# A change to a kernel

A Trainium2 kernel in raw Bass for eight cores. Each change is traced through the code before it is run; then its result is given, and at the end why.

## The inputs

From the reference program:

~~~python
D_MODEL = 2048
BATCH = 2
SEQ = 4096
DEPTH = 1
DEC_BATCH = 4
DEC_SEQ = 2048
MIX_WIDTH = D_MODEL
ATTN_WIDTH = MIX_WIDTH // 2
FOURIER_WIDTH = MIX_WIDTH - ATTN_WIDTH
HEAD_DIM = 128
N_HEADS = ATTN_WIDTH // HEAD_DIM
N_FOURIER_GROUPS = 4
FOURIER_GROUP_DIM = FOURIER_WIDTH // N_FOURIER_GROUPS
ROPE_THETA = 500000.0
ROPE_DIM = HEAD_DIM // 4
DILATED_PATTERNS = ((128, 1), (512, 4), (2048, 16))
QUERY_BLOCK = 128
RMS_EPS = 1e-6
IN_WIDTH = 4 * ATTN_WIDTH + 2 * FOURIER_WIDTH
def setup_inputs(seed: int = 0) -> dict:
    key = jax.random.key(seed)
    ks = jax.random.split(key, 8)
    nrm = jax.random.normal
    f32 = jnp.float32
    return {
        'x_prompt': nrm(ks[0], (BATCH, SEQ, D_MODEL), f32),
        'x_sample': nrm(ks[1], (DEC_BATCH, DEC_SEQ, D_MODEL), f32),
        'rms_gain': 1.0 + 0.02 * nrm(ks[2], (DEPTH, D_MODEL), f32),
        'w_in': nrm(ks[3], (DEPTH, D_MODEL, IN_WIDTH), f32) * (D_MODEL ** -0.5),
        'q_norm_gain': 1.0 + 0.02 * nrm(ks[4], (DEPTH, HEAD_DIM), f32),
        'k_norm_gain': 1.0 + 0.02 * nrm(ks[5], (DEPTH, HEAD_DIM), f32),
        'w_fourier': nrm(ks[6], (DEPTH, N_FOURIER_GROUPS, FOURIER_GROUP_DIM, FOURIER_GROUP_DIM), f32) * (FOURIER_GROUP_DIM ** -0.5),
        'w_out': nrm(ks[7], (DEPTH, MIX_WIDTH, D_MODEL), f32) * (MIX_WIDTH ** -0.5),
    }
~~~

## The kernel

This version passes the check below. Parts that the changes do not touch are left out, as marked.

~~~python
import math
from contextlib import ExitStack
import numpy as np
import ml_dtypes
import concourse.bass as bass
import concourse.mybir as mybir
from concourse.bass_utils import run_bass_kernel_spmd
F32 = mybir.dt.float32
BF16 = mybir.dt.bfloat16
AF = mybir.ActivationFunctionType
ALU = mybir.AluOpType
NT = 2048
DM = 2048
EPS = 1e-6
ATT_SCALE = 128 ** -0.5
BF = ml_dtypes.bfloat16
NXQ = 6
NW = 5
# ... lines 19 to 37 stand in the diff
X_SQUARES = {X_FROM[b] + i: 8 * b + 2 * i for b in X_FROM for i in range(4)}
X_ROOT = {X_FROM[b] + 4: b for b in X_FROM}
X_LOADS = {0: [(1, 2), (1, 3), (2, 0), (2, 1)], 8: [(2, 2), (2, 3), (3, 0), (3, 1)],
# ... lines 41 to 43 left out
class Item:
    def __init__(self, unit, sub, where, b):
        self.unit = unit
        self.kind, self.idx, _ = UNITS[unit]
        self.where, self.b = where, b
        self.own = where == "own"
# ... lines 50 to 55 stand in the diff
        if u < 4 or wheres == ("oth",):
            if i == 0:
                items += [Item(u + j, sub, wheres[0], b) for b in range(4) for j in range(4) for sub in range(2)]
        else:
            items += [Item(u, sub, where, b) for sub in range(2) for where in wheres
                      for b in range(N_TOKEN_BLOCKS[where])]
    n_act = n_dve = n_qk = n_ot = 0
    ot_stores = [0] * NO
    seen = set()
    for n, it in enumerate(items):
        it.n = n
        it.first = it.unit not in seen
# ... lines 68 to 85 left out
ITEMS, OT_STORES, N_EV = make_items()
N_QK = sum(it.qk for it in ITEMS)
FIRST_QK = min(it.n for it in ITEMS if it.qk)
AFTER_QK = max(it.n for it in ITEMS if it.qk) + 5
FIRST_U_OWN = min(it.n for it in ITEMS if it.kind == "u" and it.own)
QK_FREED = [it.freed[1] for it in ITEMS if it.qk]
def group_after(it):
# ... lines 93 to 103 stand in the diff
N_BLOCKS = 24
N_GROUPS = 8
MASK_ROW = "LLLLRRRRLabababR"
MASK_SECOND = {"LabR": 128 * len(MASK_ROW), "abab": 128 * len(MASK_ROW) + 512}
MASK_COLS = 128 * len(MASK_ROW) + 1024
def score_blocks():
# ... lines 110 to 112 left out
    for g, d, residues, j0 in parts:
        nq = 16 // d
        for parity in range(2):
            pieces, kinds = [], ""
            for n, r in enumerate(residues):
                js = range(j0, j0 + 4) if d < 16 else [0]
                for i in range(nq + 1):
# ... lines 120 to 124 left out
                    c0 = 128 * (mine[0] - j0) + 128 * n
# ... lines 126 to 128 left out
            blocks.append(dict(group=g, d=d, r=residues[0], pieces=pieces, first=parity == 0 and d < 16,
                               last=parity == 1 and d != 4,
                               mask=MASK_SECOND[kinds] if d == 4 else 128 * MASK_ROW.index(kinds)))
    return blocks
def columns(t, p):
    c0, ncol = p["c0"], p["ncol"]
    if p["d"] == 4:
        return t[:].rearrange("p (j m) -> p j m", j=4)[:, :, c0 // 4:(c0 + ncol) // 4]
    return t[:, c0:c0 + ncol]
def queries(q, q16, p):
# ... lines 139 to 141 left out
    if p["d"] == 16:
        return q16[:, q0:q0 + ncol]
# ... lines 144 to 153 stand in the diff
SLICES = [(1, 2, 16, 16), (1025, 2, 16, 16), (0, 4, 0, 8), (2, 4, 8, 8)]
NG = 4
def build(debug=False):
    nc = bass.Bass("TRN2", target_bir_lowering=False)
    def D(name, shape, dt, kind="ExternalInput"):
        return nc.dram_tensor(name, shape, dt, kind=kind).ap()
    x_own = D("x_own", [NT, DM], F32)
    x_t = D("x_t", [N_XB, 4, 128, 2048], F32)
    rms_g = D("rms_g", [128, 16], F32)
    w_in = D("w_in", [24, 128, 4096], F32)
    qg = D("qg", [128, 1], F32)
    kg = D("kg", [128, 1], F32)
    w_f = D("w_f", [4, 256, 256], F32)
    w_out = D("w_out", [DM, DM], F32)
    ident_d = D("ident", [128, 128], BF16)
    ones_d = D("ones", [128, 128], BF16)
    onesf_d = D("onesf", [128, 128], F32)
    pswap_d = D("pswap", [128, 128], BF16)
    rope_d = D("rope", [2, 32, 1024 + NT], F32)
    masks_d = D("masks", [128, MASK_COLS], BF16)
    dft_d = D("dft", [128, 48, 512], BF16)
    csm_d = D("csm", [128, 4, 2, 256], BF16)
# ... lines 176 to 182 stand in the diff
    UOS = D("UOS", [8, 128, NT], BF16, kind="Internal")
    US = D("US", [32, 128, 1024], BF16, kind="Internal")
    with ExitStack() as st:
        sem = lambda name: st.enter_context(nc.semaphore(name))
        def SB(stack, name, shape, dt):
            return stack.enter_context(nc.sbuf_tensor("sb_" + name, shape, dt))
        def PS(stack, name, shape, dt):
            return stack.enter_context(nc.psum_tensor("ps_" + name, shape, dt))
        def SBn(stack, name, n, shape, dt):
            return [SB(stack, "%s%d" % (name, i), shape, dt) for i in range(n)]
        def PSn(stack, name, n, shape, dt):
            return [PS(stack, "%s%d" % (name, i), shape, dt) for i in range(n)]
        ident = SB(st, "ident", [128, 128], BF16)
        ones = SB(st, "ones", [128, 128], BF16)
        pswap = SB(st, "pswap", [128, 128], BF16)
        qg_t = SB(st, "qg_t", [128, 1], F32)
        kg_t = SB(st, "kg_t", [128, 1], F32)
# ... lines 200 to 206 stand in the diff
                with ExitStack() as s3:
                    xq = SBn(s3, "xq", NXQ, [128, 4, 512], F32)
                    sqb = SBn(s3, "sqb", 2, [128, 2, 512], F32)
                    xacc = SBn(s3, "xacc", 2, [128, 512], F32)
                    onesf = SB(s3, "onesf", [128, 128], F32)
                    g16 = SB(s3, "g16", [128, 16], F32)
                    rstd = SBn(s3, "rstd", 2, [128, 512], F32)
                with ExitStack() as s3:
                    cosT = SB(s3, "cosT", [32, 1024 + NT], F32)
                    sinT = SB(s3, "sinT", [32, 1024 + NT], F32)
# ... lines 217 to 220 left out
            with ExitStack() as s2:
                with ExitStack() as s3:
# ... lines 223 to 226 left out
                    p0 = SB(s3, "p0", [128, 1], F32)
                    fg = SBn(s3, "fg", 2, [128, 4096], BF16)
                    csm = SB(s3, "csm", [128, 4, 2, 256], BF16)
                    wfb = SB(s3, "wfb", [128, 4, 2, 256], BF16)
                    fx = SBn(s3, "fx", 2, [128, 2, 128], BF16)
                    ug = SBn(s3, "ug", NG, [128, 2, 256], BF16)
                    Gm = SB(s3, "Gm", [128, 4, 4, 2, 256], BF16)
            with ExitStack() as s2:
                pacc = PSn(s2, "pacc", NA, [128, 512], F32)
                pss = PSn(s2, "pss", 2, [128, 512], F32)
# ... lines 237 to 271 stand in the diff
                    yo = SBn(s2, "yo", NX, [128, 512], F32)
                    py = PSn(s2, "py", 4, [128, 512], F32)
        d_c = sem("d_c")
        d_xq = [sem("d_xq%d" % i) for i in range(NXQ)]
        d_w = [sem("d_w%d" % i) for i in range(NW)]
        d_rope = sem("d_rope")
        d_uo = [sem("d_uo%d" % i) for i in range(2)]
# ... lines 279 to 285 stand in the diff
        d_TB = [sem("d_TB%d" % i) for i in range(2)]
        d_ur = [sem("d_ur%d" % i) for i in range(4)]
        d_mf = sem("d_mf")
# ... lines 289 to 301 left out
        s_evA = sem("s_evA")
        s_evD = sem("s_evD")
# ... lines 304 to 306 left out
        s_rs = sem("s_rs")
        s_ppq = sem("s_ppq")
# ... lines 309 to 323 stand in the diff
        s_mixA = sem("s_mixA")
        s_gm = sem("s_gm")
# ... lines 326 to 331 left out
        s_fe = sem("s_fe")
        s_fq = sem("s_fq")
        s_p0 = sem("s_p0")
        s_g = sem("s_g")
        s_ug = sem("s_ug")
# ... lines 337 to 356 left out
        def sp_store_group(h, g):
            for k in range(16):
                n = 16 * g + k
                h.wait_ge(s_ug, n + 1)
                h.dma_start(out=US[2 * k:2 * k + 2, :, 256 * g:256 * g + 256].rearrange("t p c -> p t c"),
                            in_=ug[n % NG][:]).then_inc(d_ug[n % NG], 16)
        def sp_store_block(h, it):
            tsl = slice(512 * it.b, 512 * it.b + 512)
            if it.qk:
                h.wait_ge(s_rot, it.q + 1)
            else:
                h.wait_ge(s_evA, it.freed[1])
            src = ot[it.ot][:]
            if it.kind == "q":
                h.dma_start(out=QS[it.head, :, tsl], in_=src).then_inc(d_ot[it.ot], 16)
            elif it.kind == "ga":
                h.dma_start(out=GAS[it.head, :, tsl], in_=src).then_inc(d_ot[it.ot], 16)
            elif it.kind == "gf":
# ... lines 375 to 389 stand in the diff
                    sp_load_x(h, block, quarter)
                if n == FIRST_QK:
# ... lines 392 to 394 left out
                if n == AFTER_QK:
                    h.wait_ge(s_rot, N_QK)
                    h.dma_start(out=csm[:], in_=csm_d).then_inc(d_csm, 16)
                if n < len(ITEMS):
                    it = ITEMS[n]
                    if it.own and it.kind == "u" and it.b == 0:
                        if it.head == 0:
                            h.wait_ge(s_acc, FIRST_U_OWN)
                            sp_load_uo(h, 0)
                        if it.head + 1 < 8:
                            sp_load_uo(h, it.head + 1)
                    if not it.qk and not (it.own and it.kind == "u"):
                        sp_store_block(h, it)
# ... lines 408 to 424 stand in the diff
                h.wait_ge(s_po, 8 * (i - 1))
            at = {16: 16 * i, 8: 16 * i - 8 * (i - 2)}[n]
            h.dma_start(out=TB[i % 2][:, 0:n, :], in_=dft_d[:, at:at + n, :]).then_inc(d_TB[i % 2], 16)
        def sp_load_ur(h, q):
            at = (16 + 8 * q) % 32
            to = (urO if q < 2 else urE)[:, at % 16:at % 16 + 8, :]
            h.dma_start(out=to, in_=US[at:at + 8].rearrange("t p c -> p t c")).then_inc(d_ur[q], 16)
        def sp_program(h):
            for quarter in range(4):
                sp_load_x(h, 0, quarter)
            h.dma_start(out=ident[:], in_=ident_d).then_inc(d_c, 16)
# ... lines 436 to 442 left out
            h.wait_ge(d_w[0], 16)
            sp_load_x(h, 1, 0)
# ... lines 445 to 450 stand in the diff
            for o in range(NO):
# ... lines 452 to 475 stand in the diff
            sp_load_TB(h, 2)
            sp_load_TB(h, 3)
# ... lines 478 to 491 left out
                h.wait_ge(d_yo[i], 16 * 16)
        def pool_load_unit(h, u):
# ... lines 494 to 500 stand in the diff
            if k == 0:
                return
# ... lines 503 to 507 left out
        def pool_rotate(h, it):
            p = it.q % NS
            at = 512 * it.b + (1024 if it.own else 0)
            tsl = slice(at, at + 512)
            h.wait_ge(s_evD, it.freed[1])
            h.wait_ge(d_rope, 32)
            h.tensor_tensor(out=t1[p][:], in0=ot[it.ot][0:32, :], in1=cosT[:, tsl], op=ALU.mult).then_inc(s_t1, 1)
            h.wait_ge(s_t1, it.q + 1)
            h.wait_ge(s_t2, it.q + 1)
            h.tensor_tensor(out=ot[it.ot][0:32, :], in0=t1[p][:], in1=t2[p][:], op=ALU.add).then_inc(s_rot, 1)
        def pool_fold_odd(h, ct):
            f = fg[ct % 2]
            h.wait_ge(s_fs, ct + 1)
            if ct >= 2:
                h.wait_ge(s_g, 16 * (ct // 2))
            h.tensor_tensor(out=f[:, 2049:3072], in0=ud[:, 1:1024], in1=ud[:, 2047:1024:-1], op=ALU.add)
            h.tensor_tensor(out=f[:, 3072:4096], in0=ud[:, 0:1024], in1=ud[:, 2048:1024:-1],
                            op=ALU.subtract).then_inc(s_fq, 1)
        def pool_program(h):
# ... lines 527 to 533 left out
            loaded = 4
            for n in range(len(ITEMS) + 2):
                if n in X_SQUARES:
                    pool_x_sum(h, X_SQUARES[n])
                    pool_x_sum(h, X_SQUARES[n] + 1)
# ... lines 539 to 545 stand in the diff
                    h.wait_ge(s_rot, N_QK)
                    h.dma_start(out=wfb[:], in_=w_f.rearrange("g (c p) e -> p g c e", p=128)).then_inc(d_wf, 16)
                if n == FIRST_U_OWN:
                    h.wait_ge(s_acc, FIRST_U_OWN)
                    h.memset(us[:, NT:NT + 1], 0.0)
                    h.memset(ud[:, NT:NT + 1], 0.0)
# ... lines 552 to 559 left out
            h.wait_ge(s_evD, N_EV["dve"])
            h.wait_ge(s_evA, N_EV["act"])
            for o in range(NO):
                h.wait_ge(d_ot[o], 16 * OT_STORES[o])
            for k in range(NG):
                h.wait_ge(d_ug[k], 16 * 64 // NG)
            h.wait_ge(s_fq, 8)
            for hd in range(8 + 1):
                if hd < 8:
                    h.wait_ge(d_hq[hd % 2], 16 * (hd // 2 + 1))
                    if hd >= 1:
                        h.wait_ge(s_sc, N_BLOCKS * hd)
                    h.tensor_copy(out=q16[:].rearrange("p (r m) -> p r m", r=16),
                                  in_=qT[hd % 2][:].rearrange("p (m r) -> p r m", r=16)).then_inc(s_q16, 1)
# ... lines 574 to 580 stand in the diff
            for g in range(4):
                if g == 2:
                    h.wait_ge(s_mixF, 32)
                wt = wo01 if g < 2 else wo23
                for hh in range(2):
                    c0 = 512 * g + 256 * hh
                    l0 = 512 * (g % 2) + 256 * hh
                    h.dma_start(out=wt[:, :, l0:l0 + 256],
                                in_=w_out[:, c0:c0 + 256].rearrange("(c p) n -> p c n", p=128)).then_inc(d_wo[g], 16)
# ... lines 590 to 594 left out
        def pe_wait_free(h, it):
            before = ITEMS[it.n - NA]
            if before.freed[0] == "act":
                h.wait_ge(s_evA, before.freed[1])
            else:
                h.wait_ge(s_evD, before.freed[1])
        def pe_item(h, it):
            a = it.n % NA
# ... lines 603 to 608 stand in the diff
            block = BLOCK0[it.where] + it.b
# ... lines 610 to 617 stand in the diff
            h.wait_ge(d_csm, 16)
            h.wait_ge(d_wf, 16)
            h.wait_ge(s_ln, N_QK)
            h.wait_ge(s_t2, N_QK)
            for k, (g, s, ck) in enumerate(GM_PIECES):
# ... lines 623 to 629 left out
        def pe_group(h, g):
            h.wait_ge(s_fe, 2 * g + 2)
            h.wait_ge(s_fq, 2 * g + 2)
            h.wait_ge(s_p0, 2 * (2 * g + 2))
            h.wait_ge(s_Gm, len(GM_PIECES))
            for k in range(16):
                n = 16 * g + k
                if n >= 4:
                    h.wait_ge(s_ug, n - 3)
# ... lines 639 to 646 left out
                m.then_inc(s_g, 1)
        def pe_proj(h):
            pe_x_sum(h, 0)
            for n in range(len(ITEMS) + 2):
# ... lines 651 to 668 left out
                if n >= 2 and ITEMS[n - 2].qk:
                    it = ITEMS[n - 2]
                    q = it.q
                    h.wait_ge(s_evD, it.freed[1])
# ... lines 673 to 689 stand in the diff
            block = BLOCKS[b]
            if b == 0:
                h.wait_ge(d_hk[sl], 16 * (hd // 2 + 1))
# ... lines 693 to 705 stand in the diff
        def pe_wait_group(h, hd, group):
# ... lines 707 to 748 stand in the diff
                for e in range(8):
                    n = 8 * i + e
                    if n >= 8:
                        h.wait_ge(s_mixF, n - 7)
                    for k in range(k_tiles):
# ... lines 754 to 757 left out
                        m = h.matmul(po[n % 8][:], lhsT=rows[:, (tile + k) % 16, 128 * e:128 * e + 128], rhs=TB[i % 2][:, k, :],
# ... lines 759 to 762 left out
            for n in range(64):
                g, t = n // 16, n % 16
                wt = wo01 if g < 2 else wo23
                l0 = 512 * (g % 2)
                if t == 0:
                    h.wait_ge(d_wo[g], 32)
# ... lines 769 to 775 stand in the diff
        def act_x_square(h, m):
            n = m // 2
# ... lines 778 to 786 left out
        def act_x_root(h, block):
# ... lines 788 to 793 left out
            h.activation(out=rstd[block % 2][:], in_=rstd[block % 2][:], func=AF.Exp, scale=-0.5).then_inc(s_xr, 1)
        def act_group(h, g):
            for k in range(16):
                n = 16 * g + k
                h.wait_ge(s_g, n + 1)
                if n >= NG:
                    h.wait_ge(d_ug[n % NG], 16 * (n // NG))
                h.copy(out=ug[n % NG][:], in_=pg[n % 4][:].rearrange("p (t c) -> p t c", t=2)).then_inc(s_ug, 1)
        def act_proj(h):
# ... lines 803 to 805 left out
            for n in range(len(ITEMS) + 1):
                if n < len(ITEMS):
# ... lines 808 to 814 left out
                    if n == FIRST_U_OWN:
                        for k, (g, s, ck) in enumerate(GM_PIECES):
                            h.wait_ge(s_gm, k + 1)
                            h.copy(out=Gm[:, g, s, ck, :], in_=pg[k % 4][:, 0:256]).then_inc(s_Gm, 1)
                    h.wait_ge(s_acc, n + 1)
                    if it.qk:
                        if it.q >= NS:
                            h.wait_ge(s_pss, it.q - NS + 1)
                        h.activation(out=sq[it.q % NS][:], in_=pacc[a][:], func=AF.Square).then_inc(s_sq, 1)
                    elif not (it.own and it.kind == "u"):
                        if it.ot_before:
                            h.wait_ge(d_ot[it.ot], 16 * it.ot_before)
                        if it.kind in "vu":
                            h.copy(out=ot[it.ot][:], in_=pacc[a][:]).then_inc(s_evA, 1)
                        else:
                            h.activation(out=ot[it.ot][:], in_=pacc[a][:], func=AF.Silu).then_inc(s_evA, 1)
# ... lines 831 to 835 left out
                if n >= 1 and ITEMS[n - 1].qk:
                    q = ITEMS[n - 1].q
                    h.wait_ge(s_pss, q + 1)
                    if q >= NS:
                        h.wait_ge(s_evD, QK_FREED[q - NS])
                    h.activation(out=rs[q % NS][:], in_=pss[q % 2][:], func=AF.Ln, scale=1.0 / 128,
                                 bias=EPS).then_inc(s_ln, 1)
                    h.wait_ge(s_ln, q + 1)
# ... lines 844 to 870 stand in the diff
                                 scale=-1.0).then_inc(s_reD, 1)
        def dve_x_pair(h, m):
# ... lines 873 to 891 left out
        def dve_fold(h, it):
            ct, blk = it.head, slice(512 * it.b, 512 * it.b + 512)
            h.wait_ge(s_acc, it.n + 1)
            if it.b == 0:
                h.wait_ge(d_uo[ct % 2], 16 * (ct // 2 + 1))
                if ct >= 1:
                    h.wait_ge(s_fq, ct)
                    h.wait_ge(s_p0, 2 * ct)
                    h.wait_ge(s_fe, ct)
# ... lines 901 to 903 left out
            m.then_inc(s_evD, 1)
# ... lines 905 to 908 left out
            h.wait_ge(s_evD, it.freed[1])
# ... lines 910 to 916 left out
            if ct >= 2:
                h.wait_ge(s_g, 16 * (ct // 2))
            h.wait_ge(d_c, 128)
            h.tensor_scalar(out=p0[:], in0=ud[:, 1024:1025], scalar1=minus_e, scalar2=None,
                            op0=ALU.mult).then_inc(s_p0, 1)
# ... lines 922 to 931 left out
            h.tensor_scalar(out=x[:, 1, 0:1], in0=fp[:, 512:513], scalar1=other_half, scalar2=None,
                            op0=ALU.mult).then_inc(s_fe, 1)
            h.wait_ge(s_p0, 2 * ct + 1)
            h.scalar_tensor_tensor(out=f[:, 2048:2049], in0=ud[:, 0:1], scalar=other_half, in1=p0[:],
                                   op0=ALU.mult, op1=ALU.add).then_inc(s_p0, 1)
        def dve_proj(h):
# ... lines 938 to 941 left out
            for n in range(len(ITEMS) + 2):
# ... lines 943 to 949 left out
                if n >= 1 and n - 1 < len(ITEMS) and ITEMS[n - 1].qk:
                    it = ITEMS[n - 1]
                    h.wait_ge(s_rs, it.q + 1)
                    if it.ot_before:
                        h.wait_ge(d_ot[it.ot], 16 * it.ot_before)
                    h.scalar_tensor_tensor(out=ot[it.ot][:], in0=pacc[it.n % NA][:],
                                           scalar=(qg_t if it.kind == "q" else kg_t)[:], in1=rs[it.q % NS][:],
                                           op0=ALU.mult, op1=ALU.mult).then_inc(s_evD, 1)
                if n >= 2 and ITEMS[n - 2].qk:
                    it = ITEMS[n - 2]
                    at = 512 * it.b + (1024 if it.own else 0)
                    tsl = slice(at, at + 512)
                    h.wait_ge(s_ppq, it.q + 1)
                    h.wait_ge(d_rope, 32)
                    if it.q >= NS:
# ... lines 965 to 977 stand in the diff
            bank = group % 2
            h.wait_ge(s_pv, N_BLOCKS * hd + b + 1)
            done = N_GROUPS * hd + group
# ... lines 981 to 992 stand in the diff
                            op=ALU.add).then_inc(s_aN, 1)
            h.tensor_tensor(out=vD, in0=pden[bank][:].rearrange("p (j m) -> p j m", j=4), in1=vD,
# ... lines 995 to 1010 stand in the diff
                    h.tensor_tensor(out=accN[hd % 2][:, cols], in0=accN[hd % 2][:, cols], in1=accD[hd % 2][:, cols],
                                    op=ALU.mult).then_inc(s_nD, 1)
            h.wait_ge(d_mf, 16)
            for i, (col, step, tile, k_tiles) in enumerate(SLICES):
# ... lines 1015 to 1021 stand in the diff
                h.wait_ge(d_xr[n % NX], 16 * (n // NX + 1))
                if n >= NX:
                    h.wait_ge(d_yo[n % NX], 16 * (n // NX))
                h.tensor_tensor(out=yo[n % NX][:], in0=py[n % 4][:], in1=xr[n % NX][:], op=ALU.add).then_inc(s_yo, 1)
# ... lines 1026 to 1035 left out
def _rope_tables(pos):
    half = 16
# ... lines 1038 to 1044 left out
def _dft_tables(kind):
    N = 2048 if kind == "S" else 4096
    first = 2048 if kind == "B" else 0
    def angle(n, k):
        return 2.0 * np.pi * ((n[:, None] * k[None, :]) % N).astype(np.float64) / N
    half, full = np.arange(512, dtype=np.int64), np.arange(1024, dtype=np.int64)
    out = []
    for col, step, tile, k_tiles in SLICES:
# ... lines 1053 to 1065 left out
def _csm_table(kind):
    S = 2048 if kind == "S" else 4096
    scale = 1.0 / math.sqrt(S * 256.0)
# ... lines 1069 to 1075 left out
def _sgn_table(kind):
    e = 1.0 if kind == "S" else -1.0
    own = 0.0 if kind == "S" else 1.0
# ... lines 1079 to 1093 left out
        block = np.concatenate([one[c] for c in kinds], axis=1)
# ... lines 1095 to 1100 left out
    if kind not in _CONST_CACHE:
# ... lines 1102 to 1104 left out
def make_in_maps(x_prompt, x_sample, rms_gain, w_in, q_norm_gain, k_norm_gain, w_fourier, w_out):
    ident = np.eye(128, dtype=np.float32).astype(BF)
# ... lines 1107 to 1112 left out
    shared = dict(
        rms_g=np.ascontiguousarray(rms_gain[0].reshape(16, 128).T),
        w_in=np.ascontiguousarray(w_in[0].reshape(16, 128, 24, 256).transpose(2, 1, 0, 3)).reshape(24, 128, 4096),
# ... lines 1116 to 1119 left out
        ident=ident, ones=ones, onesf=np.ones((128, 128), dtype=np.float32), pswap=psw,
# ... lines 1121 to 1123 left out
    for c in range(8):
        if c < 4:
            b, half = c // 2, c % 2
# ... lines 1127 to 1159 left out
~~~

## The check

Each version is built for the chip and then run in the instruction-level simulator with its race detector on. The run must end, and the outputs must be finite and agree with the reference within bounds. A version can fail by a data race, a semaphore race, a deadlock, NaN or inf, wrong values, a read of memory that it has not written, or a refusal by the build. The simulator fills memory that was never written with NaN and refuses most reads of bytes that still belong to an earlier tile. The race detector takes semaphore waits and drains, with what follows from them, as order. Queue order serves between TensorE's matmuls and transposes, except in the row-tile case below; on another engine it does not order a compute instruction's write after an earlier compute instruction's read, whatever the distance. It also counts as data races, when nothing orders them, two engines on one PSUM bank and 32-partition quadrant, reads included; two matmuls from different row tiles of one tiling mode into one bank and quadrant; and two Pool instructions in which different Q7 cores both read or both write the same 16 partitions, the cores being counted from each operand's start partition. A wait on an engine's compute instruction covers its earlier compute instructions. Most reads of SBUF or PSUM bytes last written under another tensor's name are refused, padding included.

## Change 1, to the kernel above

~~~diff
--- before.py
+++ after.py
@@ -19,19 +19,20 @@
 NA = 4
 NS = 3
 NO = 5
-NP = 4
+NP = 6
+NPS = 4
 NX = 4
 N_XB = 10
 BLOCK0 = {"own": 0, "oth": 4, "halo": 8}
 UNITS = ([("v", i, ("own",)) for i in range(4)]
          + [("ga", i, ("own",)) for i in range(4)]
          + [("u", i, ("oth",)) for i in range(4)]
-         + [("gf", i, ("own",)) for i in range(2)]
+         + [("gf", i, ("own",)) for i in range(3)]
          + [("q", i, ("own",)) for i in range(4)]
          + [("k", i, ("halo", "own")) for i in range(4)]
          + [("v", i, ("halo",)) for i in range(4)]
          + [("u", i, ("own",)) for i in range(4)]
-         + [("gf", i, ("own",)) for i in range(2, 4)])
+         + [("gf", i, ("own",)) for i in range(3, 4)])
 W_COL = {"q": 0, "k": 4, "v": 8, "ga": 12, "u": 16, "gf": 20}
 N_TOKEN_BLOCKS = {"own": 4, "oth": 4, "halo": 2}
 X_FROM = {1: 0, 2: 8, 3: 16, 4: 34, 5: 46, 6: 66, 7: 74, 8: 96, 9: 104}
@@ -50,6 +51,10 @@
         self.sub = sub
         self.head = 2 * self.idx + sub
         self.qk = self.kind in ("q", "k")
+        if self.kind == "v":
+            self.half = self.idx // 2
+            self.pair = unit - self.idx % 2
+            self.tile = 2 * (self.idx % 2) + sub
 def make_items():
     items = []
     for u, (kind, i, wheres) in enumerate(UNITS):
@@ -93,11 +98,19 @@
     if it.own and it.sub == 0 and it.b == 3:
         if it.kind == "u" and it.idx >= 1:
             return it.idx - 1
-        if it.kind == "gf" and it.idx == 2:
+        if it.kind == "gf" and it.idx == 3:
             return 3
     return None
+LAST_GROUP = max(it.n for it in ITEMS if group_after(it) is not None)
+def stored_before(n):
+    out = [0] * NO
+    for it in ITEMS[:n]:
+        if not (it.kind == "u" and it.own):
+            out[it.ot] = it.ot_before + (2 if it.kind in "kv" and not it.own else 1)
+    return out
 def last_item(unit):
-    return max(it.n for it in ITEMS if it.unit == unit)
+    pair = unit - UNITS[unit][1] % 2
+    return max(it.n for it in ITEMS if it.unit == unit or it.kind == "v" and it.pair == pair)
 def last_of_block(block):
     return max(it.n for it in ITEMS if it.where == "oth" and BLOCK0["oth"] + it.b == block)
 VBASE = {1: 0, 4: 17, 16: 37}
@@ -144,10 +157,6 @@
     r, m0 = q0 // 512, q0 % 512 // 4
     return q16[:].rearrange("p (j r m) -> p r j m", j=4, r=4)[:, r, :, m0:m0 + ncol // 4]
 BLOCKS = score_blocks()
-N_VT = 9
-VT_ORDER = sorted({(p["v"], p["first_key"], p["d"]) for b in BLOCKS for p in b["pieces"]})
-VT_GROUPS = [VT_ORDER[8 * g:8 * g + 8] for g in range(N_VT)]
-VT_AFTER = {2 * g + 5: g for g in range(N_VT)}
 ROW_SET = [0] * 4 + [1] * 4 + [0] * 4 + [1] * 4 + [2] * 8 + [3] * 8
 PADDED = {4: 0, 12: 1}
 GM_PIECES = [(g, s, ck) for g in range(4) for s in range(4) for ck in range(2)]
@@ -176,7 +185,7 @@
     sgn_d = D("sgn", [128, 4], F32)
     y = D("y", [NT, DM], F32, kind="ExternalOutput")
     KS = D("KS", [8, 128, 4096], BF16, kind="Internal")
-    VS = D("VS", [8, 128, 4096], BF16, kind="Internal")
+    VR = D("VR", [2, 4096, 512], BF16, kind="Internal")
     QS = D("QS", [8, 128, NT], BF16, kind="Internal")
     GAS = D("GAS", [8, 128, NT], BF16, kind="Internal")
     GFS = D("GFS", [8, 128, NT], BF16, kind="Internal")
@@ -200,7 +209,7 @@
         sgn = SB(st, "sgn", [128, 4], F32)
         with ExitStack() as sA:
             hTa = SB(sA, "hTa", [128, 16, NT], BF16)
-            wbf = SBn(sA, "wbf", NW, [128, 16, 256], BF16)
+            wbf = SB(sA, "wbf", [128, NW, 16, 256], BF16)
             ot = SBn(sA, "ot", NO, [128, 512], BF16)
             with ExitStack() as s2:
                 hTb = SB(s2, "hTb", [128, 16, 1024], BF16)
@@ -237,35 +246,36 @@
                 ppq = PSn(s2, "ppq", 2, [128, 512], F32)
                 pg = [pss[0], pss[1], ppq[0], ppq[1]]
         with ExitStack() as sM:
-            mixT = SB(sM, "mixT", [128, 16, NT], BF16)
+            mixA = SB(sM, "mixA", [128, 8, NT], BF16)
             TB0 = SB(sM, "TB0", [128, 16, 512], BF16)
             with ExitStack() as s2:
-                qT, kT, vT, Vd = [], [], [], []
-                for i in range(2):
-                    qT.append(SB(s2, "qT%d" % i, [128, NT], BF16))
-                    kT.append(SB(s2, "kT%d" % i, [128, 4096], BF16))
-                    vT.append(SB(s2, "vT%d" % i, [128, 4096], BF16))
-                    Vd.append(SB(s2, "Vd%d" % i, [128, 69, 128], BF16))
+                VA = SBn(s2, "VA", 2, [128, 32, 256], BF16)
+                accN = SBn(s2, "accN", 2, [128, NT], F32)
+                accD1 = SB(s2, "accD1", [128, NT], F32)
                 gaT = SB(s2, "gaT", [128, NT], BF16)
                 q16 = SB(s2, "q16", [128, NT], BF16)
                 PT = SBn(s2, "PT", NP, [128, 512], BF16)
-                accN = SBn(s2, "accN", 2, [128, NT], F32)
-                accD = SBn(s2, "accD", 2, [128, NT], F32)
                 mk = SB(s2, "mk", [128, MASK_COLS], BF16)
-                psc = PSn(s2, "psc", 2, [128, 512], F32)
+                VB0 = SB(s2, "VB0", [128, 37, 256], BF16)
+                kT0 = SB(s2, "kT0", [128, 4096], BF16)
+                qT0 = SB(s2, "qT0", [128, NT], BF16)
+                accD0 = SB(s2, "accD0", [128, NT], F32)
+                VB = [VB0, SB(s2, "VB1", [128, 37, 256], BF16)]
+                kT = [kT0, SB(s2, "kT1", [128, 4096], BF16)]
+                qT = [qT0, SB(s2, "qT1", [128, NT], BF16)]
+                accD = [accD0, accD1]
+                psc = PSn(s2, "psc", NPS, [128, 512], F32)
                 pnum = PSn(s2, "pnum", 2, [128, 512], F32)
                 pden = PSn(s2, "pden", 2, [128, 512], F32)
-                pvt = PSn(s2, "pvt", 2, [128, 8, 128], BF16)
             with ExitStack() as sCD:
+                mixF = SB(sCD, "mixF", [128, 8, NT], BF16)
                 with ExitStack() as s2:
+                    urE = SB(s2, "urE", [128, 16, 1024], BF16)
+                    SB(s2, "over_PT", [128, NP * 512 + MASK_COLS], BF16)
                     urO = SB(s2, "urO", [128, 16, 1024], BF16)
-                    urE = SB(s2, "urE", [128, 16, 1024], BF16)
-                    po = PSn(s2, "po", 8, [128, 512], F32)
-                with ExitStack() as s2:
-                    SB(s2, "over_urO", [128, 16, 1024], BF16)
-                    SB(s2, "over_urE", [128, 16, 1024], BF16)
                     TB = [TB0, SB(s2, "TB1", [128, 16, 512], BF16)]
                     wo01 = SB(s2, "wo01", [128, 16, 1024], BF16)
+                    po = PSn(s2, "po", 8, [128, 512], F32)
                 with ExitStack() as s2:
                     wo23 = SB(s2, "wo23", [128, 16, 1024], BF16)
                     xr = SBn(s2, "xr", NX, [128, 512], F32)
@@ -279,7 +289,9 @@
         d_ot = [sem("d_ot%d" % i) for i in range(NO)]
         d_ug = [sem("d_ug%d" % i) for i in range(NG)]
         d_mk = sem("d_mk")
-        d_hv = [sem("d_hv%d" % i) for i in range(2)]
+        d_v1 = [sem("d_v1%d" % i) for i in range(2)]
+        d_v4 = [sem("d_v4%d" % i) for i in range(2)]
+        d_v16 = [sem("d_v16%d" % i) for i in range(2)]
         d_hk = [sem("d_hk%d" % i) for i in range(2)]
         d_hq = [sem("d_hq%d" % i) for i in range(2)]
         d_ga = sem("d_ga")
@@ -309,15 +321,12 @@
         s_t1 = sem("s_t1")
         s_t2 = sem("s_t2")
         s_rot = sem("s_rot")
-        s_vt = sem("s_vt")
-        s_vd = sem("s_vd")
         s_q16 = sem("s_q16")
         s_sc = sem("s_sc")
         s_pt = sem("s_pt")
         s_pv = sem("s_pv")
         s_aN = sem("s_aN")
         s_aD = sem("s_aD")
-        s_aD0 = sem("s_aD0")
         s_lnD = sem("s_lnD")
         s_reD = sem("s_reD")
         s_nD = sem("s_nD")
@@ -375,15 +384,19 @@
                 h.dma_start(out=GFS[it.head, :, tsl], in_=src).then_inc(d_ot[it.ot], 16)
             elif it.kind == "u":
                 h.dma_start(out=UOS[it.head, :, tsl], in_=src).then_inc(d_ot[it.ot], 16)
+            elif it.kind == "v":
+                at = 512 * it.b + 128 * it.tile + (1024 if it.own else 0)
+                h.dma_start(out=VR[it.half, at:at + 128, :], in_=src).then_inc(d_ot[it.ot], 16)
+                if not it.own:
+                    h.dma_start(out=VR[it.half, at + 3072:at + 3200, :], in_=src).then_inc(d_ot[it.ot], 16)
             else:
-                T = KS if it.kind == "k" else VS
                 if it.own:
                     at = 1024 + 512 * it.b
-                    h.dma_start(out=T[it.head, :, at:at + 512], in_=src).then_inc(d_ot[it.ot], 16)
+                    h.dma_start(out=KS[it.head, :, at:at + 512], in_=src).then_inc(d_ot[it.ot], 16)
                 else:
-                    h.dma_start(out=T[it.head, :, tsl], in_=src).then_inc(d_ot[it.ot], 16)
+                    h.dma_start(out=KS[it.head, :, tsl], in_=src).then_inc(d_ot[it.ot], 16)
                     at = 3072 + 512 * it.b
-                    h.dma_start(out=T[it.head, :, at:at + 512], in_=src).then_inc(d_ot[it.ot], 16)
+                    h.dma_start(out=KS[it.head, :, at:at + 512], in_=src).then_inc(d_ot[it.ot], 16)
         def sp_proj(h):
             for n in range(len(ITEMS) + 2):
                 for block, quarter in X_LOADS.get(n, []):
@@ -408,17 +421,48 @@
                     g = group_after(it)
                     if g is not None:
                         sp_store_group(h, g)
+                    if n == LAST_GROUP:
+                        sp_load_first_head(h)
                 if n >= 2 and ITEMS[n - 2].qk:
                     sp_store_block(h, ITEMS[n - 2])
+        def sp_load_first_head(h):
+            h.wait_ge(s_fq, 8)
+            h.wait_ge(s_fe, 8)
+            h.wait_ge(s_p0, 16)
+            h.wait_ge(s_g, 64)
+            for o, stores in enumerate(stored_before(FIRST_U_OWN)):
+                h.wait_ge(d_ot[o], 16 * stores)
+            sp_load_head(h, 0)
+            h.dma_start(out=mk[:], in_=masks_d).then_inc(d_mk, 16)
+            sp_load_v1(h, 0)
+            sp_load_v4(h, 0)
         def sp_load_head(h, hd):
             sl = hd % 2
             if hd >= 2:
-                h.wait_ge(s_vt, N_VT * (hd - 1))
                 h.wait_ge(s_sc, N_BLOCKS * (hd - 1))
                 h.wait_ge(s_q16, hd - 1)
-            h.dma_start(out=vT[sl][:], in_=VS[hd]).then_inc(d_hv[sl], 16)
             h.dma_start(out=kT[sl][:], in_=KS[hd]).then_inc(d_hk[sl], 16)
             h.dma_start(out=qT[sl][:], in_=QS[hd]).then_inc(d_hq[sl], 16)
+        def v_rows(pair, first, n):
+            c0 = 256 * (pair % 2)
+            return VR[pair // 2, first:first + n, c0:c0 + 256]
+        def sp_load_v1(h, pair):
+            if pair >= 2:
+                h.wait_ge(s_pv, 2 * N_BLOCKS * (pair - 1))
+            h.dma_start(out=VB[pair % 2][:, 0:17, :], in_=v_rows(pair, 960, 2176).rearrange("(i p) c -> p i c", p=128)
+                        ).then_inc(d_v1[pair % 2], 16)
+        def sp_load_v4(h, pair):
+            for i in range(5):
+                h.dma_start(out=VB[pair % 2][:, 17 + i:37:5, :],
+                            in_=v_rows(pair, 768 + 512 * i, 512).rearrange("(p r) c -> p r c", r=4)
+                            ).then_inc(d_v4[pair % 2], 16)
+        def sp_load_v16(h, pair):
+            if pair >= 2:
+                h.wait_ge(s_pv, 2 * N_BLOCKS * (pair - 1))
+            for i in range(2):
+                h.dma_start(out=VA[pair % 2][:, i:32:2, :],
+                            in_=v_rows(pair, 2048 * i, 2048).rearrange("(p r) c -> p r c", r=16)
+                            ).then_inc(d_v16[pair % 2], 16)
         def sp_load_TB(h, i):
             first, step, tile, n = SLICES[i]
             if i >= 2:
@@ -445,6 +489,7 @@
             sp_load_x(h, 1, 1)
             sp_proj(h)
             h.wait_ge(s_acc, len(ITEMS))
+            sp_load_v16(h, 0)
             h.wait_ge(s_rot, N_QK)
             h.wait_ge(s_evD, N_EV["dve"])
             h.wait_ge(s_evA, N_EV["act"])
@@ -452,24 +497,30 @@
                 h.wait_ge(d_ot[o], 16 * OT_STORES[o])
             for k in range(NG):
                 h.wait_ge(d_ug[k], 16 * 64 // NG)
-            h.wait_ge(s_fq, 8)
-            h.dma_start(out=mk[:], in_=masks_d).then_inc(d_mk, 16)
-            sp_load_head(h, 0)
             h.dma_start(out=gaT[:], in_=GAS[0]).then_inc(d_ga, 16)
             for hd in range(8):
                 if hd + 1 < 8:
                     sp_load_head(h, hd + 1)
+                if hd % 2 == 0 and hd < 6:
+                    pair = hd // 2 + 1
+                    sp_load_v1(h, pair)
+                    sp_load_v4(h, pair)
+                    sp_load_v16(h, pair)
+                if hd == 6:
+                    sp_load_TB(h, 0)
+                    h.wait_ge(s_pv, 6 * N_BLOCKS)
+                    sp_load_ur(h, 0)
                 if hd == 7:
-                    sp_load_TB(h, 0)
-                    h.wait_ge(s_pv, 7 * N_BLOCKS)
-                    sp_load_ur(h, 0)
+                    h.wait_ge(s_sc, 7 * N_BLOCKS)
+                    h.wait_ge(s_q16, 7)
+                    h.wait_ge(s_nD, 4 * 7)
                     sp_load_ur(h, 1)
-                    h.dma_start(out=mixT[:, 8:16, :], in_=GFS.rearrange("c p k -> p c k")).then_inc(d_mf, 16)
                 if hd >= 1:
                     h.wait_ge(s_mixA, hd)
                     h.dma_start(out=gaT[:], in_=GAS[hd]).then_inc(d_ga, 16)
+            h.wait_ge(s_pv, 8 * N_BLOCKS)
+            h.dma_start(out=mixF[:], in_=GFS.rearrange("c p k -> p c k")).then_inc(d_mf, 16)
             h.wait_ge(s_mixA, 8)
-            h.wait_ge(s_pv, 8 * N_BLOCKS)
             sp_load_TB(h, 1)
             sp_load_ur(h, 2)
             sp_load_ur(h, 3)
@@ -494,7 +545,7 @@
             if u >= NW:
                 h.wait_ge(s_acc, last_item(u - NW) + 1)
             kind, i, _ = UNITS[u]
-            h.dma_start(out=wbf[u % NW][:], in_=w_in[W_COL[kind] + i].rearrange("p (c n) -> p c n", c=16)
+            h.dma_start(out=wbf[:, u % NW], in_=w_in[W_COL[kind] + i].rearrange("p (c n) -> p c n", c=16)
                         ).then_inc(d_w[u % NW], 16)
         def pool_x_sum(h, m):
             block, k = m // 8, m % 8
@@ -539,7 +590,7 @@
                 if n == 12:
                     pool_load_unit(h, loaded)
                     loaded += 1
-                if n < len(ITEMS) and n == last_item(ITEMS[n].unit) and loaded < len(UNITS):
+                while n >= 25 and loaded < len(UNITS) and last_item(loaded - NW) == n:
                     pool_load_unit(h, loaded)
                     loaded += 1
                 if n == AFTER_QK:
@@ -574,7 +625,7 @@
                 if hd >= 1:
                     h.wait_ge(s_nD, 4 * hd)
                     h.wait_ge(d_ga, 16 * hd)
-                    h.tensor_tensor(out=mixT[:, hd - 1, :], in0=accN[(hd - 1) % 2][:], in1=gaT[:],
+                    h.tensor_tensor(out=mixA[:, hd - 1, :], in0=accN[(hd - 1) % 2][:], in1=gaT[:],
                                     op=ALU.mult).then_inc(s_mixA, 1)
             h.wait_ge(s_mixA, 8)
             h.wait_ge(s_pv, 8 * N_BLOCKS)
@@ -603,6 +654,8 @@
             sl = it.unit % NW
             if it.first:
                 h.wait_ge(d_w[sl], 16 * (it.unit // NW + 1))
+                if it.kind == "v" and it.unit == it.pair:
+                    h.wait_ge(d_w[(it.unit + 1) % NW], 16 * ((it.unit + 1) // NW + 1))
             if it.n >= NA:
                 pe_wait_free(h, it)
             src = tokens(it)
@@ -610,8 +663,14 @@
             for c in range(16):
                 if c % 4 == 0:
                     h.wait_ge(s_h, 4 * block + c // 4 + 1)
-                m = h.matmul(pacc[a][:], lhsT=wbf[sl][:, c, 128 * it.sub:128 * it.sub + 128], rhs=src[:, c, :],
-                             start=c == 0, stop=c == 15)
+                if it.kind == "v":
+                    s0 = it.pair % NW
+                    m = h.matmul(pacc[a][:].rearrange("p (u e) -> p u e", u=2),
+                                 lhsT=src[:, c, 128 * it.tile:128 * it.tile + 128], rhs=wbf[:, s0:s0 + 2, c, :],
+                                 start=c == 0, stop=c == 15)
+                else:
+                    m = h.matmul(pacc[a][:], lhsT=wbf[:, sl, c, 128 * it.sub:128 * it.sub + 128], rhs=src[:, c, :],
+                                 start=c == 0, stop=c == 15)
                 if c == 15:
                     m.then_inc(s_acc, 1)
         def pe_maps(h):
@@ -673,17 +732,6 @@
                     if q >= 2:
                         h.wait_ge(s_t2, q - 1)
                     h.matmul(ppq[q % 2][:], lhsT=pswap[:], rhs=ot[it.ot][:], start=True, stop=True).then_inc(s_ppq, 1)
-        def pe_vtrans(h, hd, g):
-            sl = hd % 2
-            n = N_VT * hd + g
-            if g == 0:
-                h.wait_ge(d_hv[sl], 16 * (hd // 2 + 1))
-            if n >= 2:
-                h.wait_ge(s_vd, n - 1)
-            for j, (vi, k0, d) in enumerate(VT_GROUPS[g]):
-                m = h.transpose(out=pvt[n % 2][:, j, :], in_=vT[sl][:, k0:k0 + 127 * d + 1:d], identity=ident[:])
-                if j == len(VT_GROUPS[g]) - 1:
-                    m.then_inc(s_vt, 1)
         def pe_scores(h, hd, b):
             sl = hd % 2
             n = N_BLOCKS * hd + b
@@ -693,13 +741,13 @@
                 h.wait_ge(d_hq[sl], 16 * (hd // 2 + 1))
             if b == 8:
                 h.wait_ge(s_q16, hd + 1)
-            if n >= 2:
-                h.wait_ge(s_pt, n - 1)
-            h.matmul(psc[n % 2][:], lhsT=ident[:], rhs=mk[:, block["mask"]:block["mask"] + 512], start=True, stop=False)
+            if n >= NPS:
+                h.wait_ge(s_pt, n - NPS + 1)
+            h.matmul(psc[n % NPS][:], lhsT=ident[:], rhs=mk[:, block["mask"]:block["mask"] + 512], start=True, stop=False)
             for k, p in enumerate(block["pieces"]):
                 d, k0 = p["d"], p["first_key"]
                 last = k == len(block["pieces"]) - 1
-                m = h.matmul(columns(psc[n % 2], p), lhsT=kT[sl][:, k0:k0 + 127 * d + 1:d],
+                m = h.matmul(columns(psc[n % NPS], p), lhsT=kT[sl][:, k0:k0 + 127 * d + 1:d],
                              rhs=queries(qT[sl], q16, p), start=False, stop=last)
                 if last:
                     m.then_inc(s_sc, 1)
@@ -707,42 +755,48 @@
             n = N_GROUPS * hd + group - 2
             if n < 0:
                 return
-            b_hd, b_g = n // N_GROUPS, n % N_GROUPS
             h.wait_ge(s_aN, n + 1)
-            if b_g < 4:
-                h.wait_ge(s_aD0, 4 * b_hd + b_g + 1)
-            else:
-                h.wait_ge(s_aD, 4 * b_hd + b_g - 4 + 1)
+            h.wait_ge(s_aD, n + 1)
+        def v_tile(hd, v):
+            cols = slice(128 * (hd % 2), 128 * (hd % 2) + 128)
+            if v < VBASE[16]:
+                return VB[hd // 2 % 2][:, v, cols]
+            return VA[hd // 2 % 2][:, v - VBASE[16], cols]
         def pe_values(h, hd, b):
             n = N_BLOCKS * hd + b
             block = BLOCKS[b]
             bank = block["group"] % 2
             num, den = pnum[bank], pden[bank]
             h.wait_ge(s_pt, n + 1)
-            if b == 0:
-                h.wait_ge(s_vd, N_VT * (hd + 1))
+            if hd % 2 == 0:
+                sl, pairs = hd // 2 % 2, hd // 4 + 1
+                if b == 0:
+                    h.wait_ge(d_v1[sl], 16 * pairs)
+                if b == 8:
+                    h.wait_ge(d_v4[sl], 5 * 16 * pairs)
+                if b == 10:
+                    h.wait_ge(d_v16[sl], 2 * 16 * pairs)
             if block["first"]:
                 pe_wait_group(h, hd, block["group"])
             for k, p in enumerate(block["pieces"]):
-                h.matmul(columns(num, p), lhsT=Vd[hd % 2][:, p["v"], :], rhs=columns(PT[n % NP], p),
+                h.matmul(columns(num, p), lhsT=v_tile(hd, p["v"]), rhs=columns(PT[n % NP], p),
                          start=block["first"] and k == 0, stop=block["last"] and k == len(block["pieces"]) - 1)
             h.matmul(den[:], lhsT=ones[:], rhs=PT[n % NP][:], start=block["first"], stop=block["last"]).then_inc(s_pv, 1)
         def pe_program(h):
             h.wait_ge(d_c, 128)
             pe_proj(h)
             h.wait_ge(d_mk, 16)
-            for g in range(N_VT):
-                pe_vtrans(h, 0, g)
-            for n in range(8 * N_BLOCKS + 2):
+            h.wait_ge(s_evA, N_EV["act"])
+            h.wait_ge(s_evD, N_EV["dve"])
+            h.wait_ge(s_ug, 64)
+            h.wait_ge(s_rot, N_QK)
+            for n in range(8 * N_BLOCKS + 3):
                 if n < 8 * N_BLOCKS:
-                    hd, b = n // N_BLOCKS, n % N_BLOCKS
-                    pe_scores(h, hd, b)
-                    if hd + 1 < 8 and b in VT_AFTER:
-                        pe_vtrans(h, hd + 1, VT_AFTER[b])
-                if n >= 2:
-                    pe_values(h, (n - 2) // N_BLOCKS, (n - 2) % N_BLOCKS)
+                    pe_scores(h, n // N_BLOCKS, n % N_BLOCKS)
+                if n >= 3:
+                    pe_values(h, (n - 3) // N_BLOCKS, (n - 3) % N_BLOCKS)
             h.wait_ge(s_aN, 8 * N_GROUPS)
-            h.wait_ge(s_aD, 8 * 4)
+            h.wait_ge(s_aD, 8 * N_GROUPS)
             for i, (col, step, tile, k_tiles) in enumerate(SLICES):
                 h.wait_ge(d_TB[i % 2], 16 * (i // 2 + 1))
                 rows = urO if tile == 16 else urE
@@ -769,7 +823,7 @@
                 if n >= 4:
                     h.wait_ge(s_yo, n - 3)
                 for c in range(16):
-                    m = h.matmul(py[n % 4][:], lhsT=mixT[:, c, 128 * t:128 * t + 128], rhs=wt[:, c, l0:l0 + 512],
+                    m = h.matmul(py[n % 4][:], lhsT=(mixA if c < 8 else mixF)[:, c % 8, 128 * t:128 * t + 128], rhs=wt[:, c, l0:l0 + 512],
                                  start=c == 0, stop=c == 15)
                     if c == 15:
                         m.then_inc(s_py, 1)
@@ -844,27 +898,17 @@
                     h.activation(out=rs[q % NS][:], in_=rs[q % NS][:], func=AF.Exp, scale=-0.5).then_inc(s_rs, 1)
         def act_program(h):
             act_proj(h)
-            for n in range(8 * N_BLOCKS + 8):
+            for n in range(8 * N_BLOCKS + 9):
                 hd, b = n // N_BLOCKS, n % N_BLOCKS
                 if n < 8 * N_BLOCKS:
                     h.wait_ge(s_sc, n + 1)
                     if n >= NP:
                         h.wait_ge(s_pv, n - NP + 1)
-                    h.activation(out=PT[n % NP][:], in_=psc[n % 2][:], func=AF.Exp, scale=ATT_SCALE).then_inc(s_pt, 1)
-                if 2 <= n < 8 * N_BLOCKS + 2:
-                    hd, b = (n - 2) // N_BLOCKS, (n - 2) % N_BLOCKS
-                    block = BLOCKS[b]
-                    if block["d"] == 1 and block["last"]:
-                        group = block["group"]
-                        h.wait_ge(s_pv, N_BLOCKS * hd + b + 1)
-                        if hd >= 2:
-                            h.wait_ge(s_nD, 4 * (hd - 1))
-                        h.copy(out=accD[hd % 2][:, 512 * group:512 * group + 512],
-                               in_=pden[group % 2][:]).then_inc(s_aD0, 1)
-                if n >= N_BLOCKS + 4 and (n - 4) % N_BLOCKS < 4:
-                    hd, part = (n - 4) // N_BLOCKS - 1, (n - 4) % N_BLOCKS
+                    h.activation(out=PT[n % NP][:], in_=psc[n % NPS][:], func=AF.Exp, scale=ATT_SCALE).then_inc(s_pt, 1)
+                if n >= N_BLOCKS + 5 and (n - 5) % N_BLOCKS < 4:
+                    hd, part = (n - 5) // N_BLOCKS - 1, (n - 5) % N_BLOCKS
                     cols = slice(512 * part, 512 * part + 512)
-                    h.wait_ge(s_aD, 4 * (hd + 1))
+                    h.wait_ge(s_aD, N_GROUPS * (hd + 1))
                     h.activation(out=accD[hd % 2][:, cols], in_=accD[hd % 2][:, cols], func=AF.Ln).then_inc(s_lnD, 1)
                     h.wait_ge(s_lnD, 4 * hd + part + 1)
                     h.activation(out=accD[hd % 2][:, cols], in_=accD[hd % 2][:, cols], func=AF.Exp,
@@ -965,13 +1009,6 @@
                         h.wait_ge(s_rot, it.q - NS + 1)
                     h.tensor_tensor(out=t2[it.q % NS][:], in0=ppq[it.q % 2][0:32, :], in1=sinT[:, tsl],
                                     op=ALU.mult).then_inc(s_t2, 1)
-        def dve_vd(h, hd, g):
-            n = N_VT * hd + g
-            h.wait_ge(s_vt, n + 1)
-            if hd >= 2:
-                h.wait_ge(s_pv, N_BLOCKS * (hd - 1))
-            k = len(VT_GROUPS[g])
-            h.tensor_copy(out=Vd[hd % 2][:, 8 * g:8 * g + k, :], in_=pvt[n % 2][:, 0:k, :]).then_inc(s_vd, 1)
         def dve_group(h, hd, b):
             group, d, r = BLOCKS[b]["group"], BLOCKS[b]["d"], BLOCKS[b]["r"]
             aN, aD = accN[hd % 2], accD[hd % 2]
@@ -981,12 +1018,12 @@
             if d == 1:
                 if hd >= 2:
                     h.wait_ge(s_mixA, hd - 1)
+                    h.wait_ge(s_nD, 4 * (hd - 1))
                 h.tensor_copy(out=aN[:, 512 * group:512 * group + 512], in_=pnum[bank][:]).then_inc(s_aN, 1)
+                h.tensor_copy(out=aD[:, 512 * group:512 * group + 512], in_=pden[bank][:]).then_inc(s_aD, 1)
                 return
             h.wait_ge(s_aN, done)
-            h.wait_ge(s_aD0, 4 * (hd + 1))
-            if group > 4:
-                h.wait_ge(s_aD, 4 * hd + group - 4)
+            h.wait_ge(s_aD, done)
             vN = aN[:].rearrange("p (m j r) -> p r j m", j=4, r=4)[:, r]
             vD = aD[:].rearrange("p (m j r) -> p r j m", j=4, r=4)[:, r]
             h.tensor_tensor(out=vN, in0=pnum[bank][:].rearrange("p (j m) -> p j m", j=4), in1=vN,
@@ -995,16 +1032,12 @@
                             op=ALU.add).then_inc(s_aD, 1)
         def dve_program(h):
             dve_proj(h)
-            for g in range(N_VT):
-                dve_vd(h, 0, g)
-            for n in range(8 * N_BLOCKS + 9):
+            for n in range(8 * N_BLOCKS + 10):
                 hd, b = n // N_BLOCKS, n % N_BLOCKS
-                if hd + 1 < 8 and b in VT_AFTER:
-                    dve_vd(h, hd + 1, VT_AFTER[b])
-                if 2 <= n < 8 * N_BLOCKS + 2 and BLOCKS[(n - 2) % N_BLOCKS]["last"]:
-                    dve_group(h, (n - 2) // N_BLOCKS, (n - 2) % N_BLOCKS)
-                if n >= N_BLOCKS + 5 and (n - 5) % N_BLOCKS < 4:
-                    hd, part = (n - 5) // N_BLOCKS - 1, (n - 5) % N_BLOCKS
+                if 3 <= n < 8 * N_BLOCKS + 3 and BLOCKS[(n - 3) % N_BLOCKS]["last"]:
+                    dve_group(h, (n - 3) // N_BLOCKS, (n - 3) % N_BLOCKS)
+                if n >= N_BLOCKS + 6 and (n - 6) % N_BLOCKS < 4:
+                    hd, part = (n - 6) // N_BLOCKS - 1, (n - 6) % N_BLOCKS
                     cols = slice(512 * part, 512 * part + 512)
                     h.wait_ge(s_reD, 4 * hd + part + 1)
                     h.wait_ge(s_aN, N_GROUPS * (hd + 1))
@@ -1015,7 +1048,7 @@
                 for e in range(8):
                     n = 8 * i + e
                     h.wait_ge(s_po, n + 1)
-                    mix = mixT[:, 8 + e, col:min(col + 512 * step, NT):step]
+                    mix = mixF[:, e, col:min(col + 512 * step, NT):step]
                     h.tensor_tensor(out=mix, in0=po[n % 8][:], in1=mix, op=ALU.mult).then_inc(s_mixF, 1)
             for n in range(64):
                 h.wait_ge(s_py, n + 1)
~~~

### Trace

Step 1. Hunks in order.
- Constants: NP 4→6 (PT), new NPS=4 (psc). UNITS: gf 0..2 before q, gf 3 last.
- Item: half, pair, tile for v. group_after moves to gf idx 3. LAST_GROUP, stored_before, pair-aware last_item are new.
- VT_* removed. VS becomes VR [2,4096,512].
- wbf becomes one tensor [128,NW,16,256].
- Attention and Fourier SBUF layout: mixT is split into mixA and mixF; VA, VB replace vT, Vd; psc has 4 banks; pvt is removed.
- Semaphores d_v1, d_v4, d_v16 in; d_hv, s_vt, s_vd, s_aD0 out.
- SP: v stores, early head load, v loads, later mixF load. Pool: weight loading. PE: v items with tokens stationary, attention with lag 3. ACT and DVE: accD copy moves to DVE, lags grow.

Step 2. Units and slots. Order: v own 0-3, ga 4-7, u oth 8-11, gf 12-14, q 15-18, k 19-22, v halo 23-26, u own 27-30, gf 31. A v pair needs adjacent slots u%5, because the code reads `wbf[:, s0:s0 + 2, c, :]`. Pairs: 0 → slots 0,1; 2 → 2,3; 23 → 3,4; 25 → 0,1. No pair starts at slot 4, so none wraps. With gf at two units the halo pair would start at 22 (2,3) and 24 (4, wrap), which is what the moved gf avoids. `self.pair = unit - self.idx % 2` gives 0,0,2,2,23,23,25,25.

Step 3. Does last_item pair correctly? `pair = unit - UNITS[unit][1] % 2`; for a non-v unit, `it.kind == "v" and it.pair == pair` could match a v pair by accident. Unit 27 is u 0, pair 27: no. Unit 5 is ga 1, pair 4: no v pair is 4. Unit 24 gives 23. No accidental hit.

Step 4. Pool loads. Units 0-3 are loaded first (`loaded = 4`), at n=12 unit 4, then `while n >= 25 and ... last_item(loaded - NW) == n`. Items of group u<4: `i == 0` emits b, j, sub for units u..u+3, 32 items per group of four; both ga and v are own, so u<4 takes units 0-3 as items 0-31: per b, 8 items. For b=3: n=24..31, unit j=0 at 24,25; 1 at 26,27; 2 at 28,29; 3 at 30,31. last_item(0)=last_item(1)=27, last_item(2)=last_item(3)=31. Unit 5 and 6 load at 27, 7 and 8 at 31. Unit 9 needs last_item(4). Units 4-7 are not u<4 and not oth: each runs 8 items: 32-39, and so on; unit 4 ends 39. Unit 9 at 39, 10 at 47, 11 at 55, 12 at 63. u oth 8-11: items 64-95; last of 8 at 89, 9 at 91, 10 at 93, 11 at 95: units 13-16. gf 96-119: 17,18,19 at 103,111,119. q 120-151: 20-23. k 19-22: 12 items each, 152-199: units 24-27 at 163,175,187,199. v halo: 2 subs × 2 blocks = 4 items each: 200-215. Unit 23 has 200-203, 24 has 204-207, last_item(23)=last_item(24)=207: units 28, 29 at 207; 25/26 end 215: 30, 31. Loads stay monotone in n, so the while never skips one. The first wait for unit 24's weights comes with item 200; unit 24 loads at 163. Unit 5's load waits for `s_acc >= 28`, PE's own progress, and PE needs unit 5 at item 40. No cycle there.

X_FROM values 34, 46, 66, 74, 96, 104 are tied to item order: blocks 4-7 are used from 64, which does not move; blocks 8, 9 (halo) are used first by k at 152, before 144. The roots at 100 and 108 come earlier still; they reuse an oth block's storage through last_of_block, 64+... ≤95. Consistent.

Step 5. The v item. Sub and idx within a pair give tile = 2*(idx%2)+sub, 0..3, a token tile of 128. Output [128 tokens, 512 columns], viewed `"p (u e) -> p u e", u=2`, 512 fp32, one bank. Moving operand: [128,2,256], 512 columns, legal. Columns: unit 0,1 are heads 0-3, half = idx//2, 512 columns = four heads. VR [half, token, 512] matches `at = 512*b + 128*tile + 1024`. The halo b 0,1 goes to 0-1023 and again to 3072-4095. The old layout used the same places. Item weights: at unit 0's first item, PE waits both slots, d_w[0]≥16 and d_w[1]≥16; for 23: slot 4, `16*(24//5+1)`=80; unit 24 is the fifth on slot 4 (4,9,14,19,24). Correct. The other unit of the pair repeats its own wait.
Does the second unit also need the first? PE in order has waited. Token order: item (b, j, sub) in group 0 uses j=0 first, good.

Stored values: ot[it.ot] is [128,512], kind "v" is evicted by `h.copy` from pacc. Store `out=VR[it.half, at:at+128, :]`, shape [128,512], two DMAs for halo, each 16. OT_STORES counting is left out (lines 68-85), but stored_before uses `2 if it.kind in "kv" and not it.own else 1`, the same as the old two-store rule.

Step 6. v_rows and tiles. VBASE {1:0,4:17,16:37}. Total 69 tiles: VB 37 and VA 32. `VB[:,0:17]` from rows 960..3135: 17 tiles of 128 contiguous keys. d=1 first key presumably 960+128i (lines 120-128 left out): window of 128 keys centred 64 back fits 1024-64. d=4: rows 768+512i, key r+4p; index 17+5r+i by `17 + i:37:5` (4 residues, 5 tiles). 17+i,22+i,27+i,32+i: 4 entries. d=16: rows 2048i, index 2r+i. Index of v for d is in left-out lines, likely base + r*(nq+1)+i, with nq+1 = 5 and 2. 5*4=20, 2*16=32 agree.
`v_rows(...)[512 rows].rearrange("(p r) c -> p r c", r=4)`: [128,4,256], row p*4+r. Matches. Slice 17+i:37:5 for i=4: 21,26,31,36: four. Good. Descriptor counts: 4·128=512 runs, small; VA 16·128 runs. Partition is dim 0.
Column c0=256*(pair%2), half = pair//2: pair = heads 2p,2p+1; half 0 = heads 0-3. v_tile picks 128*(hd%2). Correct.

Step 7. SBUF layout per partition. Common: ident 256, ones 256, pswap 256, gains and sgn small: S≈0.8 KiB+. sA: hTa 64 KiB (0-64), wbf 5×8=40 KiB (64-104), ot 5 KiB (104-109), then s2: hTb 32 KiB (109-141), xq 48 and more beyond; cosT, sinT 24 KiB; the other s2: us, ud... (left out), fg 16 K, csm 4 K, wfb 4 K, ug 4 K, Gm 16 K.
sM: mixA 32 KiB (0-32), TB0 16 (32-48), VA 2×16 (48-80), accN 16 (80-96), accD1 8 (96-104), gaT 4 (104-108), q16 4 (108-112), PT 6 (112-118), mk: 128*16+1024=3072 cols = 6 KiB (118-124), VB0 37*512=18.5 KiB (124-142.5), kT0 8 (142.5-150.5), qT0 4 (-154.5), accD0 8 (-162.5), VB1 18.5 (-181), kT1 8 (-189), qT1 4 (-193). Fits under 208.
sCD: mixF 32 KiB (48-80, over VA), urE 32 (80-112, over accN, accD1, gaT, q16), over_PT (6·512+3072)·2=12 KiB (112-124), urO 32 (124-156: VB0, kT0, qT0, 1.5 KiB of accD0), TB1 16 (156-172: accD0 rest, VB1 start), wo01 32 (172-204). 204 KiB plus S about 1 KiB: against 208 usable, under. In bytes: 204*1024=208896; constants: ident, ones, pswap 768, qg, kg 8, sgn 16 = 792; padding to 32 B each is at most tens of bytes. Total ≈209700 of about 212,800; margin ≈3.1 KB. Final scope: mixF 48-80, wo23 32 (80-112), xr 8, yo 8 (112-128): within urE, over_PT, and urO's first 4 KiB. Fits.

Step 8. The early load: sp_load_first_head at n == LAST_GROUP. LAST_GROUP is gf idx 3 sub 0 b 3: unit 31 starts at item 216+32=248, n=251. Writes kT0, qT0, mk, VB0: 118-154.5 KiB. What was there? hTb ends at 141 KiB (109-141); ot 104-109 is untouched (mk begins 118). So 118-141 is hTb: tokens other and halo, last read by v halo, item 215. From 109 on, in the later scope: us, ud, fp, fg etc; above 141, cosT and sinT, and xq before them. Does an order cover each? 

Lines 217-226 are left out, so the exact offsets are not certain. The printed names in the later scope are p0, fg 16, csm 4, wfb 4, fx, ug 4, Gm. If the four hidden lines hold uo 8 KiB and fp32 us, ud, fp (about 20 KiB), fg ends near 153 and ug starts near 162. Then, of the later scope, 118-154.5 covers at most us, uo, ud, fp, p0, fg, csm: waits s_fq 8, s_fe 8, s_p0 16, s_g 64 close them all, and s_g also closes hTb (PE's earlier reads). With bf16 versions ug would start near 152 and meet qT0 without a d_ug wait. This stays the open risk.
KS, QS, VR are read after `d_ot >= 16*stores` for items below 216, so the DRAM writes have landed.

Step 9. Other early writes. accD0 (154.5-162.5) is written by DVE; PE's values(5) follows scores(8), which waits `s_q16`, and Pool waits d_ug before q16. Only groups 0 and 1 (to 158.5) come before that. gaT and q16 over ot wait on d_ot. VB1, kT1 come after SP's d_ug waits. VA follows `s_acc` of all items.

Step 10. PSUM: psc 4 + pnum 2 + pden 2 = 8 banks over pacc, pss, ppq; PE waits s_evA, s_evD, s_ug, s_rot first. Score n=4 waits s_pt 1; PT n=6 waits s_pv 1. At the last trip n=194 PE does values(191). Group waits s_aN and s_aD count 8 per head, matching both DVE copies.

Step 11. SP cycles? At hd=2, pair 2 waits s_pv 48, met at PE n=50, needing kT of head 2, loaded at hd=1. At hd=6, s_pv 144 frees VB0 for urO[0:8] (124-140). At hd=7, s_sc 168, s_q16 7, s_nD 28 free kT0, qT0, accD0; gaT 6 was loaded at hd=6. PE's d_v16 for head 4 is 64, two loads of two. Final nD: ACT's last n=200, DVE's 201, inside both ranges. No cycle.

Step 12. Tail. mixF over VA after s_pv 192; urE and TB1 after s_mixA 8; wo01 likewise; wo23 after s_mixF 32. po follows s_aN and s_aD 64.

Step 13. No certain fault was found. The riskiest access is the early load of qT0 and kT0 over the fold buffers, closed by `h.wait_ge(s_g, 64)` and its neighbours if ug lies above. A pass is the forecast, with a data race there as the alternative.

Verdict before the run: it passes the check (chance of passing: 76 in 100).

### Result

The version passed the check. It also gave the right result on a Trainium2 chip.

## Why change 1 passed

A near version deadlocked:

~~~text
DeadlockException: Deadlock detected!
simulate(): machine quiescent with 5 timeline(s) still parked — deadlock:
  Core 0: PL waits for DVE, DVE waits for ACT, ACT waits for PE, PE waits for PL.
  Core 0: PL is stuck at I-14425 (EventSemaphore, just before kernel.py:557): s_xh (Sem158) is 56 and must be >= 58. DVE I-12595 (TensorTensor, kernel.py:922) would add 1, but comes 24 instructions after I-12571, where DVE is stuck; 23 more instructions would add to it.
[cut]
~~~

From that version to this one:

~~~diff
--- before.py
+++ after.py
@@ -591,5 +591,5 @@
                     pool_load_unit(h, loaded)
                     loaded += 1
-                if n < len(ITEMS) and n == last_item(ITEMS[n].unit) and loaded < len(UNITS):
+                while n >= 25 and loaded < len(UNITS) and last_item(loaded - NW) == n:
                     pool_load_unit(h, loaded)
                     loaded += 1
@@ -1033,5 +1033,5 @@
         def dve_program(h):
             dve_proj(h)
-            for n in range(8 * N_BLOCKS + 9):
+            for n in range(8 * N_BLOCKS + 10):
                 hd, b = n // N_BLOCKS, n % N_BLOCKS
                 if 3 <= n < 8 * N_BLOCKS + 3 and BLOCKS[(n - 3) % N_BLOCKS]["last"]:
~~~

The fragile place is the weight loading. Because of the pair clause in `last_item`, units 0 and 1 both end at item 27, and units 2 and 3 both at 31.

The near version tests `n == last_item(ITEMS[n].unit)` and so loads at most one unit per `n`. Unit 4 comes at n=12, then 5, 6, 7, 8, 9 and 10 at 27, 31, 39, 47, 55 and 63. Unit 11 would only follow at 89, yet item 70 is its first use, and PE waits there on `d_w`. Before 89, Pool must do the sums for `X_SQUARES[74]` = 56, and the message has it stuck on `s_xh` at 56, needing 58. Pool waits for DVE, DVE for ACT, ACT for PE, PE for Pool. That PE's wait is the one for unit 11 is likely, since the message does not name it. The other line that differs, the end of DVE's attention loop, comes after `dve_proj` and is not the fault reported here. It is a second fault: with 9 the loop ends at n=200, the last part of head 7 at n=201 is left out, and `s_nD` stops at 31 where Pool waits for 32.

`while n >= 25 and loaded < len(UNITS) and last_item(loaded - NW) == n` loads every unit whose slot came free at `n`: 5 and 6 at 27, 7 and 8 at 31, 11 at 55, ahead of item 70. The deciding rule, from code and message, is that each freed slot must cause its own load before Pool blocks on work behind that weight.

The trace in hindsight. The forecast was right. Step 4 decided it: it walked the loads to 5 and 6 at 27, 7 and 8 at 31, 11 at 55, and all recount. Step 11's count of DVE's last trip, n=201, covers the near version's other fault. Step 4 did not say what one load per trip would do, which the near run shows.

Step 8 rested on left-out lines: the layout of `us`, `ud`, `fg` and `ug` was guessed, and its open doubt was `qT0` meeting `ug`. Step 6 guessed the key and tile indices. The pass in the simulator settles both doubts there for this layout, and the chip run gave the right result.

To carry over. When several units begin to share one last use, recount a loader that fires once per last use: every freed slot needs its own load, before the loading engine can block on work that depends on it.
